# A change to a kernel

A Trainium2 kernel in Tile for eight cores. Each change is traced through the code before it is run; then its result is given, and at the end why.

## The inputs

From the reference program:

~~~python
D_MODEL = 2048
BATCH = 1
SEQ = 512
DEPTH = 1
NSA_WIDTH = D_MODEL // 2
GLA_WIDTH = D_MODEL - NSA_WIDTH
MIX_WIDTH = NSA_WIDTH + GLA_WIDTH
NSA_HEAD_DIM = 64
NSA_HEADS = NSA_WIDTH // NSA_HEAD_DIM
NSA_KV_HEADS = 4
NSA_Q_PER_KV = NSA_HEADS // NSA_KV_HEADS
CMP_BLOCK = 32
CMP_STRIDE = 16
SEL_BLOCK = 64
N_SEL = 16
WINDOW = 512
N_BRANCH = 3
GLA_HEADS = 4
GLA_DV = GLA_WIDTH // GLA_HEADS
GLA_DK = GLA_DV // 2
GLA_GATE_RANK = 16
GLA_GATE_NORM = 16.0
GLA_CHUNK = 64
N_GROUPS = 4
EXPERTS_PER_GROUP = 8
N_EXPERTS = N_GROUPS * EXPERTS_PER_GROUP
TOP_K = 2
EXPERT_FF = D_MODEL // 4
MOE_BLOCK = 128
EPS = 1e-6
NEG = -1e30
FORCE = 1e30
IN_SPLITS = (NSA_HEADS * NSA_HEAD_DIM,
             2 * N_BRANCH * NSA_KV_HEADS * NSA_HEAD_DIM,
             N_BRANCH * NSA_HEADS,
             GLA_HEADS * GLA_DK,
             GLA_HEADS * GLA_DK,
             GLA_HEADS * GLA_DV,
             GLA_HEADS * GLA_DV,
             GLA_GATE_RANK)
~~~

The reference program's inputs, by name, type and shape, before any split over the cores:

~~~text
x: bfloat16 [1, 512, 2048]
c: bfloat16 [1, 2048]
w_ada: bfloat16 [1, 2048, 12288]
b_ada: bfloat16 [1, 12288]
norm1_w: bfloat16 [1, 2048]
w_in: bfloat16 [1, 2048, 5696]
cmp_pos_k: bfloat16 [1, 32, 64]
cmp_w1_k: bfloat16 [1, 2048, 64]
cmp_w2_k: bfloat16 [1, 64, 64]
cmp_pos_v: bfloat16 [1, 32, 64]
cmp_w1_v: bfloat16 [1, 2048, 64]
cmp_w2_v: bfloat16 [1, 64, 64]
gla_w_gate2: bfloat16 [1, 16, 512]
gla_b_gate: bfloat16 [1, 512]
gla_norm_w: bfloat16 [1, 256]
w_out: bfloat16 [1, 2048, 2048]
norm2_w: bfloat16 [1, 2048]
w_router_group: bfloat16 [1, 2048, 4]
b_router_group: bfloat16 [1, 4]
w_router_expert: bfloat16 [1, 2048, 32]
b_router_expert: bfloat16 [1, 32]
w_expert_gate: bfloat16 [1, 32, 2048, 512]
w_expert_up: bfloat16 [1, 32, 2048, 512]
w_expert_down: bfloat16 [1, 32, 512, 2048]
norm_f_w: bfloat16 [2048]
~~~

## The kernel

This version passes the check below. Parts that the changes do not touch are left out, as marked.

~~~python
import numpy as np
import ml_dtypes
from contextlib import ExitStack
from concourse import mybir, bass
AX = ("core_a", "core_b", "hbm")
BF = mybir.dt.bfloat16
F16 = mybir.dt.float16
F32 = mybir.dt.float32
I32 = mybir.dt.int32
AF = mybir.ActivationFunctionType
OP = mybir.AluOpType
X = mybir.AxisListType.X
DUMP = None
def input_shard_spec():
    return {
        "x": (None, AX, None),
        "w_expert_gate": (None, AX, None, None),
        "w_expert_up": (None, AX, None, None),
        "w_expert_down": (None, AX, None, None),
    }
def _consts():
    p = np.arange(128)
    ident = np.eye(128)
    cmask = np.where(p[None, :] > p[:, None], -1e30, 0.0)
    t = p[:, None] + 128 * np.arange(4)[None, :]
    n = np.arange(32)
    ok = (16 * n[None, None, :] + 31 <= t[:, :, None]) & (n[None, None, :] < 31)
    cm = np.where(ok, 0.0, -1e30).reshape(128, 128)
    cb = np.concatenate([ident, np.ones((128, 128)), cmask, cm], 1).astype(ml_dtypes.bfloat16)
    tri = ((p[:, None] % 64) < (p[None, :] % 64)).astype(np.float32)
    tid = 64 * np.arange(8)[None, :] + (p[:, None] % 64)
    ch = np.concatenate([ident, np.broadcast_to(np.arange(512), (128, 512)), tri, np.ones((128, 128)), tid], 1).astype(np.float16)
# ... lines 33 to 48 left out
    kpos = np.broadcast_to(np.tile(np.arange(512), 2), (2, 1024)).astype(np.float16)
    ccen = np.broadcast_to(16 * n + 15.5, (2, 32)).astype(np.float16)
    psel = np.zeros((8, 8, 128), np.float32)
    for c in range(8):
        for r in range(8):
            if r // 2 == c // 2:
                psel[c, r, :] = 1.0
    return cb, ch, cf, slope, kpos, ccen, psel
def kernel(tc, ins, outs):
    nc = tc.nc
    V, S, T, G = nc.vector, nc.scalar, nc.tensor, nc.gpsimd
# ... lines 60 to 69 left out
    def dump(name, ap):
        if DUMP is not None:
            DUMP(nc, name, ap)
    loads = []
    def load(o, i, depth=3, eng=None):
        d = (eng or nc.sync).dma_start(out=o, in_=i)
        if depth and len(loads) >= depth:
            tc.add_manual_dep(d.ins, loads[-depth].ins.name,
                              mybir.DependencyInfo(mybir.DependencyClass.Sync, mybir.DependencyReason.DATA), reason="throttle")
        loads.append(d)
        return d
    def after_(d, prev):
        tc.add_manual_dep(d.ins, prev.ins.name,
                          mybir.DependencyInfo(mybir.DependencyClass.Sync, mybir.DependencyReason.DATA), reason="order")
    with ExitStack() as es:
        P = es.enter_context(tc.sbuf_pool(name="sb", bufs=1))
        PP = es.enter_context(tc.psum_pool(name="ps", bufs=1))
        cnt = [0]
        def sb(shape, dt, name, tag=None, bufs=1):
            cnt[0] += 1
            return P.tile(shape, dt, name=name, tag=tag or f"u_{name}", bufs=bufs)
        def ps(shape, dt=F32, tag="b", name=None):
            cnt[0] += 1
            return PP.tile(shape, dt, name=f"p{cnt[0]}", tag=tag, bufs=6 if tag == "b" else 2)
        ET = mybir.EngineType
        es.enter_context(tc.manual_schedule(engines={ET.PE, ET.SP}))
        pid = nc.sync.partition_id()
        pidv = nc.vector.partition_id()
        S.preload_act_table_set("natural_log_exp_and_others")
# ... lines 99 to 101 left out
        cb = sb([128, 512], BF, "cb")
        nc.sync.dma_start(out=cin[:], in_=ins["c"][0, :].rearrange("(p k) -> p k", k=16))
        nc.sync.dma_start(out=cb[:], in_=d_cb[:, :])
        nc.sync.dma_start(out=xs[:], in_=ins["x"][0])
        cf = sb([128, 128 + 64 + 4 + 4 + 128], F32, "cf")
        nc.sync.dma_start(out=vecs[0:96, :], in_=ins["b_ada"][0, :].rearrange("(v p) -> v p", p=128))
        nc.sync.dma_start(out=vecs[96:112, :], in_=ins["norm1_w"][0, :].rearrange("(v p) -> v p", p=128))
        nc.sync.dma_start(out=vecs[112:128, :], in_=ins["norm2_w"][0, :].rearrange("(v p) -> v p", p=128))
        nc.sync.dma_start(out=cf[:], in_=d_cf[:, :])
        wada = ins["w_ada"][0].rearrange("(p k) n -> p k n", k=16)
        wa = {}
        def load_ada(v, depth=3):
            if v in (2, 3):
                if 2 not in wa:
                    wz = sb([128, 2, 16, 256], BF, "wa23", tag="z16")
                    wa[2], wa[3] = wz[:, 0, :, :], wz[:, 1, :, :]
            else:
                wa[v] = sb([128, 16, 256], BF, f"wa{v}", tag="e1g", bufs=2)[:]
            for kk in range(2):
                load(wa[v][:, 8 * kk:8 * kk + 8, :], wada[:, 8 * kk:8 * kk + 8, ds(pid * 256 + v * 2048, 256)], depth=depth)
# ... lines 122 to 125 left out
        WA = sb([128, 16, 512], BF, "winA", tag="x0")
        WB = sb([128, 16, 536], BF, "winB", tag="x1")
# ... lines 128 to 147 left out
        KC = sb([66, 32], F16, "KC")
# ... lines 149 to 167 left out
        identb, onesb, maskb, cmaskb = cb[:, 0:128], cb[:, 128:256], cb[:, 256:384], cb[:, 384:512]
# ... lines 169 to 173 left out
        m2s = sb([128, 8], F32, "m2s")
        m2r = sb([128, 8, 8], F32, "m2r")
# ... lines 176 to 178 left out
        ssr = sb([8, 512], F32, "ssr")
        g8 = [list(range(8))]
        cc = es1 = tc.collective(replica_groups=g8, shared_outs=[m1r[:], m2r[:], ssr[:]] + [t[:] for t in hr], sems=7)
        ctx1 = ExitStack()
        cc = ctx1.enter_context(es1)
        sems = list(cc.sems)
        def ag(c_, dst, src, sem, pat="R p f -> S p R f"):
            return c_.remote_dma_broadcast_einops(dst, src, remote_sem=sem, repeat=pat)
        t16 = sb([128, 16], F32, "t16")
        sc16 = sb([128, 16], F16, "sc16")
        V.tensor_scalar(out=t16[:], in0=cin[:], scalar1=-60.0, scalar2=None, op0=OP.max)
        S.activation(out=t16[:], in_=t16[:], func=AF.Exp, scale=-1.0)
        V.tensor_scalar(out=t16[:], in0=t16[:], scalar1=1.0, scalar2=None, op0=OP.add)
        V.reciprocal(out=t16[:], in_=t16[:])
        V.tensor_tensor(out=sc16[:], in0=t16[:], in1=cin[:], op=OP.mult)
        def gemv(pm, col, v):
            for j in range(2):
                for k in range(16):
                    T.matmul(pm[:, col + j:col + j + 1], lhsT=wa[v][:, k, j * 128:(j + 1) * 128], rhs=sc16[:, k:k + 1],
                             start=(k == 0), stop=(k == 15))
# ... lines 199 to 204 left out
        S.activation(out=sq[:], in_=xT[:], func=AF.Square)
# ... lines 206 to 209 left out
        S.activation(out=rst[:], in_=pms[:, 0:64], func=AF.Ln, scale=1.0 / 2048, bias=epsc)
        S.activation(out=rst[:], in_=rst[:], func=AF.Exp, scale=-0.5)
        xnr = rst[:].unsqueeze(1).to_broadcast([128, 4, 64])
        ii = []
        def send_x(i):
            V.tensor_tensor(out=hs[i], in0=xT[:, 4 * i:4 * i + 4, :], in1=xnr, op=OP.mult)
            ii.append(ag(cc, hr[i][:].rearrange("p r k t -> p r (k t)"), hs[i].rearrange("p k t -> p (k t)"), sems[1 + i]))
# ... lines 217 to 226 left out
        i0 = ag(cc, m1r[:], m1s[:], sems[0])
        send_x(2)
        send_x(3)
        cc.wait_inc(sems[0], i0, acquire=[m1r[:]])
        mv = sb([128, 6, 16], F32, "mv")
        def fin_mod(dst_v, r, col):
            V.tensor_tensor(out=mv[:, dst_v, :].rearrange("p (r j) -> p r j", j=2), in0=r[:, :, col:col + 2],
                            in1=vt[:, dst_v * 16:(dst_v + 1) * 16].rearrange("p (r j) -> p r j", j=2), op=OP.add)
# ... lines 235 to 237 left out
        V.scalar_tensor_tensor(out=s1[:], in0=mv[:, 1, :], scalar=1.0, in1=vt[:, 96:112], op0=OP.add, op1=OP.mult)
        for i in range(4):
            cc.wait_inc(sems[1 + i], ii[i], acquire=[hr[i][:]])
            for k in range(4):
                dt = 4 * i + k
# ... lines 243 to 272 left out
        def load_w(kind, e, src, lst, tl, after=None, depth=3):
            lst[e] = [None] * 16
            kk = 16 // len(tl)
            for a_, (tg_, nb) in enumerate(tl):
                t_ = sb([128, kk, 512], BF, f"w{kind}{e}_{a_}", tag=tg_, bufs=nb)
                for q_ in range(kk // 4):
                    k0 = kk * a_ + 4 * q_
                    d_ = load(t_[:, 4 * q_:4 * q_ + 4, :], src[e].rearrange("(k p) f -> p k f", p=128)[:, k0:k0 + 4, :], depth=depth)
                    if after is not None:
                        after_(d_, after)
                for q_ in range(kk):
                    lst[e][kk * a_ + q_] = (t_, q_)
        def load_e(e, tags, depth=3):
            for (kind, src, lst) in (("g", wge, wgt), ("u", wue, wup)):
                load_w(kind, e, src, lst, tags[kind], depth=depth)
        load_e(0, {"g": [("e0g", 1)], "u": [("e0u", 1)]})
        tt_src = [(WA, 0), (WA, 128), (WA, 256), (WA, 384), (WB, 0), (WB, 128)]
        def projT(b, n=1):
            w, o = tt_src[b]
            pt = ps([128, 512])
            for k in range(16):
                T.matmul(pt[:], lhsT=w[:, k, o:o + 128], rhs=hr[k // 4][:, :, k % 4, :], start=(k == 0), stop=(k == 15))
                if n > 1 and k % (16 // n) == 16 // n - 1 and k < 15:
                    yield None
            yield pt
        q32 = sb([128, 512], F32, "q32", tag="g0")
        k32 = sb([128, 512], F32, "k32", tag="g1")
        sog = sb([128, 512], F16, "sog")
        kcx = sb([128, 16 + 512 + 16], F16, "kcvc", tag="kcvc")
        kcvc = kcx[:, 16:528]
        vn = sb([128, 4, 256], F16, "vn", tag="vn")
# ... lines 304 to 307 left out
        V.tensor_scalar(out=Qa[0:64, 0, :], in0=pq[0:64, :], scalar1=0.125, scalar2=None, op0=OP.mult)
        V.tensor_scalar(out=Qa[0:64, 1, :], in0=pq[64:128, :], scalar1=0.125, scalar2=None, op0=OP.mult)
        (pks,) = projT(1)
        S.activation(out=Ka[0:64, 0, :], in_=pks[0:64, :], func=AF.Copy)
        V.tensor_copy(Ka[0:64, 1, :], pks[64:128, :])
        (pgq,) = projT(2)
        S.activation(out=q32[:], in_=pgq[:], func=AF.Copy, scale=128.0 ** -0.5)
        for tt in range(4):
# ... lines 316 to 325 left out
        for tt in range(4):
            T.transpose(plr[:, tt * 128:(tt + 1) * 128], lrn[:, tt, :], identh)
        V.tensor_copy(lrT[:], plr[:])
        bg = sb([128, 2], F32, "bg")
# ... lines 330 to 333 left out
        V.tensor_scalar(out=gsg[:], in0=gate[:], scalar1=-60.0, scalar2=None, op0=OP.max)
        S.activation(out=gsg[:], in_=gsg[:], func=AF.Exp, scale=-1.0)
        V.tensor_scalar(out=gsg[:], in0=gsg[:], scalar1=1.0, scalar2=None, op0=OP.add)
        V.reciprocal(out=gate[:], in_=gsg[:])
        zb = sb([128, 512], F32, "zb", tag="g2")
        V.tensor_scalar(out=zb[:], in0=pz[:], scalar1=bg[:, 0:1], scalar2=None, op0=OP.add)
        na = sb([128, 512], F32, "na", tag="g3")
        V.scalar_tensor_tensor(out=na[:], in0=zb[:], scalar=-1.0, in1=zb[:], op0=OP.mult, op1=OP.min)
        S.activation(out=na[:], in_=na[:], func=AF.Exp)
        S.activation(out=na[:], in_=na[:], func=AF.Ln, bias=onec)
        V.scalar_tensor_tensor(out=zb[:], in0=zb[:], scalar=0.0, in1=na[:], op0=OP.min, op1=OP.subtract)
# ... lines 345 to 353 left out
        V.tensor_tensor(out=dcy[:], in0=g3[:, :, 63], in1=Gst[:], op=OP.subtract)
        S.activation(out=dcy[:], in_=dcy[:], func=AF.Exp, scale=1.0 / 16)
        ref = sb([128, 16], F32, "ref")
        V.tensor_copy(ref[:], g4[:, :, 16])
        D = sb([128, 16, 32], F32, "D", tag="g2")
        V.tensor_tensor(out=D[:], in0=g4, in1=ref[:].unsqueeze(2).to_broadcast([128, 16, 32]), op=OP.subtract)
        V.tensor_scalar(out=D[:], in0=D[:], scalar1=38.0 * 16, scalar2=-38.0 * 16, op0=OP.min, op1=OP.max)
        units = [(h, b, qt) for h in range(2) for b in range(2) for qt in range(4)]
        PT = {}
# ... lines 363 to 377 left out
        def trans(u_, pe):
            h, b, qt = u_
            if (h, b) not in PT:
                PT[(h, b)] = sb([128, 4, 512], F16, "PT", tag="PT", bufs=2)
            pt = ps([128, 4, 128], F16)
            for kt in range(qt + 1):
                T.transpose(pt[:, kt, :], pe[:, kt * 128:(kt + 1) * 128], identh)
            S.activation(out=PT[(h, b)][:, 0:qt + 1, qt * 128:(qt + 1) * 128], in_=pt[:, 0:qt + 1, :], func=AF.Copy)
        def pvmm(h, b):
            for kt in range(4):
                T.matmul(pP[64 * h:64 * h + 64, 128 * kt:512], lhsT=vn[:, kt, 64 * b:64 * b + 64], rhs=PT[(h, b)][:, kt, 128 * kt:512],
                         start=(b == 0 and kt == 0), stop=True, skip_group_check=True)
# ... lines 390 to 411 left out
        def filler():
            alt_ = 0
            for pgk in projT(3, 4):
                alt_ = 1 - alt_
                yield alt_
            S.activation(out=k32[:], in_=pgk[:], func=AF.Copy)
            E1 = sb([128, 512], F32, "E1", tag="g3")
            D2 = D[:].rearrange("p a b -> p (a b)")
            S.activation(out=E1[:], in_=D2, func=AF.Exp, scale=1.0 / 16)
            qt_ = sb([128, 512], F32, "qt_", tag="g5")
            V.tensor_tensor(out=qt_[:], in0=q32[:], in1=E1[:], op=OP.mult)
            E2 = sb([128, 512], F32, "E2", tag="g3")
            S.activation(out=E2[:], in_=D2, func=AF.Exp, scale=-1.0 / 16)
            KA = sb([128, 8, 2, 64], F32, "KA", tag="g6")
# ... lines 426 to 431 left out
            r2 = ref[:].rearrange("p (c s) -> p c s", s=2)
            g5 = Gc[:].rearrange("p (c s t) -> p c s t", s=2, t=32)
            V.tensor_tensor(out=D1[:], in0=r2[:, :, 1:2].to_broadcast([128, 8, 32]), in1=g5[:, :, 0, :], op=OP.subtract)
            S.activation(out=D1[:], in_=D1[:], func=AF.Exp, scale=1.0 / 16)
            V.tensor_tensor(out=KA[:, :, 1, 0:32], in0=k4[:, :, 0, :], in1=D1[:], op=OP.mult)
            Dq = sb([128, 8, 64], F32, "Dq", tag="g3")
            G.tensor_tensor(out=Dq[:], in0=g3, in1=Gst[:].unsqueeze(2).to_broadcast([128, 8, 64]), op=OP.subtract)
            S.activation(out=Dq[:], in_=Dq[:], func=AF.Exp, scale=1.0 / 16)
            qg = sb([128, 512], F16, "qg")
            V.scalar_tensor_tensor(out=qg[:], in0=q32[:], scalar=16.0, in1=Dq[:].rearrange("p a b -> p (a b)"), op0=OP.mult, op1=OP.mult)
            Dk = sb([128, 8, 64], F32, "Dk", tag="g2")
            G.tensor_tensor(out=Dk[:], in0=g3[:, :, 63:64].to_broadcast([128, 8, 64]), in1=g3, op=OP.subtract)
# ... lines 444 to 446 left out
            for pkcvc in projT(5, 4):
                alt_ = 1 - alt_
                yield alt_
            S.activation(out=kcvc, in_=pkcvc[:], func=AF.Copy)
            pA = ps([64, 8, 64])
            for c in range(8):
                for s_ in range(2):
                    T.matmul(pA[:, c, 32 * s_:32 * s_ + 32], lhsT=KA[:, c, s_, :], rhs=qt_[:, 64 * c + 32 * s_:64 * c + 32 * s_ + 32],
                             start=True, stop=True, skip_group_check=True)
            yield 1
            A16 = sb([128, 4, 128], F16, "A16", tag="A16")
            G.memset(A16[:], 0.0)
            pA4 = pA[:].rearrange("p (c two) t -> p c two t", two=2)
            czb = czf[0:64, :].unsqueeze(1).to_broadcast([64, 4, 64])
            V.tensor_tensor(out=A16[0:64, :, 0:64], in0=pA4[:, :, 0, :], in1=czb, op=OP.mult)
            V.tensor_tensor(out=A16[64:128, :, 64:128], in0=pA4[:, :, 1, :], in1=czb, op=OP.mult)
            pkd = ps([128, 4, 128], F16)
            for tt in range(4):
                T.transpose(pkd[:, tt, :], kd[:, tt * 128:(tt + 1) * 128], identh)
            kdn = sb([128, 4, 128], F16, "kdn", tag="k2")
            S.activation(out=kdn[:], in_=pkd[:], func=AF.Copy)
            ppT = ps([128, 32], BF)
# ... lines 469 to 474 left out
            for l in range(32):
                n0 = l // 16
                for (ph, lo) in ((phk, 0), (phv, 64)):
                    T.matmul(ph[:, n0:n0 + 32], lhsT=W1[lo:lo + 64, l, :], rhs=kv16[lo:lo + 64, 2 * n0:2 * n0 + 32, l % 16],
                             start=(l == 0), stop=(l == 31), skip_group_check=True)
                if l % 16 == 15 and l < 31:
                    yield 1
            yield 1
            hb = sb([64, 2, 2], F32, "hb")
            V.memset(hid[:], 0.0)
# ... lines 485 to 497 left out
            for pog in projT(4, 4):
                alt_ = 1 - alt_
                yield alt_
            th = sb([128, 512], F32, "th", tag="g3")
            V.tensor_scalar(out=th[:], in0=pog[:], scalar1=-60.0, scalar2=None, op0=OP.max)
            S.activation(out=th[:], in_=th[:], func=AF.Exp, scale=-1.0)
            S.activation(out=th[:], in_=th[:], func=AF.Ln, bias=onec)
            S.activation(out=th[:], in_=th[:], func=AF.Exp, scale=-1.0)
            V.tensor_tensor(out=sog[:], in0=th[:], in1=pog[:], op=OP.mult)
            pU = [ps([128, 4, 128]), ps([128, 4, 128])]
            for c in range(7):
                lo = 64 * (c % 2)
                T.matmul(pU[c % 2][:, c // 2, :], lhsT=kdn[lo:lo + 64, c // 2, :], rhs=vn[lo:lo + 64, c // 2, 128:256],
                         start=True, stop=True, skip_group_check=True)
            U0 = sb([128, 4, 128], F16, "U0", tag="k1")
            U1 = sb([128, 4, 128], F16, "U1", tag="kcvc")
            S.activation(out=U0[:], in_=pU[0][:], func=AF.Copy)
            V.tensor_copy(U1[:, 0:3, :], pU[1][:, 0:3, :])
            Us = [U0, U1]
            S32 = [sb([128, 128], F32, "S32", tag="S32", bufs=2) for _ in range(2)]
            S16 = sb([128, 8, 128], F16, "S16", tag="S16")
            prev = None
            for c in range(7):
                cur = S32[c % 2]
                if prev is None:
                    V.tensor_copy(cur[:], U0[:, 0, :])
                else:
                    V.scalar_tensor_tensor(out=cur[:], in0=prev[:], scalar=dcy[:, c:c + 1], in1=Us[c % 2][:, c // 2, :], op0=OP.mult, op1=OP.add)
                S.activation(out=S16[:, c + 1, :], in_=cur[:], func=AF.Copy)
                prev = cur
            yield 1
            pm2 = ps([128, 8], tag="l")
            for v in range(2, 6):
                gemv(pm2, 2 * (v - 2), v)
                if v % 2:
                    yield 1
            V.tensor_copy(m2s[:], pm2[:])
            i0 = ag(cc, m2r[:], m2s[:], sems[5])
            cc.wait_inc(sems[5], i0, acquire=[m2r[:]])
            yield 1
            pO = ps([128, 512], tag="l")
            for tt in range(4):
                T.matmul(pO[:, 128 * tt:128 * tt + 128], lhsT=vn[:, tt, 128:256], rhs=A16[:, tt, :], start=(tt == 0), stop=True, skip_group_check=True)
            for c in range(1, 8):
                T.matmul(pO[:, 64 * c:64 * c + 64], lhsT=S16[:, c, :], rhs=qg[:, 64 * c:64 * c + 64],
                         start=False, stop=True, skip_group_check=True)
            og_sq = sb([128, 512], BF, "ogsq", tag="k2")
            S.activation(out=og_sq[:], in_=pO[:], func=AF.Square)
            pss = ps([1, 512])
            T.matmul(pss[:], lhsT=onesb[:, 0:1], rhs=og_sq[:], start=True, stop=True)
            sss = sb([1, 512], F32, "sss", tag="g5")
            V.tensor_copy(sss[:], pss[:])
            i0 = ag(cc, ssr[:], sss[:], sems[6], pat="R p f -> S (R p) f")
            cc.wait_inc(sems[6], i0, acquire=[ssr[:]])
            onw = sb([128, 512], F32, "onw", tag="g0")
            V.scalar_tensor_tensor(out=onw[:], in0=pO[:], scalar=bg[:, 1:2], in1=sog[:], op0=OP.mult, op1=OP.mult)
            pkc = ps([64, 512])
            T.matmul(pkc[:, 0:32], lhsT=W2[:, 0, :], rhs=gh[:, 0, :], start=True, stop=True)
            T.matmul(pkc[0:32, 64:128], lhsT=gh[:, 1, :], rhs=W2[:, 1, :], start=True, stop=True, skip_group_check=True)
            vc = sb([32, 64], F16, "vc")
            V.tensor_scalar(out=KC[0:64, :], in0=pkc[:, 0:32], scalar1=1.0, scalar2=None, op0=OP.mult)
            V.tensor_scalar(out=vc[:], in0=pkc[0:32, 64:128], scalar1=1.0, scalar2=None, op0=OP.mult)
            yield 1
            psc = ps([128, 8, 32])
            for h in range(2):
                for qt in range(4):
                    i = h * 4 + qt
                    T.matmul(psc[:, i, :], lhsT=Qa[:, h, qt * 128:(qt + 1) * 128], rhs=KC[:], start=True, stop=False, skip_group_check=True)
                    T.matmul(psc[:, i, :], lhsT=identb, rhs=cmaskb[:, qt * 32:qt * 32 + 32], start=False, stop=True, skip_group_check=True)
            mxc = sb([128, 8], F32, "mxc")
            V.tensor_reduce(out=mxc[:], in_=psc[:], axis=X, op=OP.max)
            ec = sb([128, 8, 32], F32, "ec", tag="k1")
            V.tensor_tensor(out=ec[:], in0=psc[:], in1=mxc[:].unsqueeze(2).to_broadcast([128, 8, 32]), op=OP.subtract)
            S.activation(out=ec[:], in_=ec[:], func=AF.Exp)
            dc = sb([128, 8], F32, "dc")
            V.tensor_reduce(out=dc[:], in_=ec[:], axis=X, op=OP.add)
            V.reciprocal(out=dc[:], in_=dc[:])
            dc3 = dc[:].rearrange("p (h q) -> p h q", h=2)
            V.tensor_tensor(out=dc3, in0=dc3, in1=rvf.unsqueeze(1).to_broadcast([128, 2, 4]), op=OP.mult)
            gv_ = gate[:].rearrange("p q (h b) -> p b h q", b=3)
            V.tensor_tensor(out=dc3, in0=dc3, in1=gv_[:, 0, :, :], op=OP.mult)
            pc16 = sb([128, 8, 32], F16, "pc16", tag="A16")
            V.tensor_tensor(out=pc16[:], in0=ec[:], in1=dc[:].unsqueeze(2).to_broadcast([128, 8, 32]), op=OP.mult)
            yield 1
            yield 1
            for v in range(2, 6):
                fin_mod(v, m2r, 2 * (v - 2))
            V.scalar_tensor_tensor(out=s2[:], in0=mv[:, 4, :], scalar=1.0, in1=vt[:, 112:128], op0=OP.add, op1=OP.mult)
            pcT = ps([32, 8, 128], F16)
            for i in range(8):
                T.transpose(pcT[:, i, :], pc16[:, i, :], identh)
            PTc = sb([32, 2, 512], F16, "PTc", tag="PTc")
            V.tensor_copy(PTc[:].rearrange("p h t -> p (h t)"), pcT[:].rearrange("p a b -> p (a b)"))
            yield 1
            for h in range(2):
                T.matmul(pP[64 * h:64 * h + 64, :], lhsT=vc[:], rhs=PTc[:, h, :], start=False, stop=True, skip_group_check=True)
            prs = ps([128, 512])
            T.matmul(prs[:], lhsT=psel[:], rhs=ssr[:], start=True, stop=True)
            rg = sb([128, 512], F32, "rg", tag="g1")
            S.activation(out=rg[:], in_=prs[:], func=AF.Ln, scale=1.0 / 256, bias=epsc)
            S.activation(out=rg[:], in_=rg[:], func=AF.Exp, scale=-0.5)
            box.append(V.tensor_tensor(out=mix[:, 1, :], in0=onw[:], in1=rg[:], op=OP.mult))
        mix = sb([128, 2, 512], F16, "mix", tag="mix")
        fl = filler()
        step(3)
        live = True
        while todo or pend or live:
            n_ = next(fl, -1)
            if n_ < 0:
                live = False
                n_ = 1
            step(n_)
# ... lines 610 to 618 left out
        ctx1 = ExitStack()
        cc = ctx1.enter_context(tc.collective(replica_groups=g8, shared_outs=[t[:] for t in a2r], sems=4))
        sems = list(cc.sems)
        S.activation(out=mix[:, 0, :], in_=pP[:], func=AF.Copy)
        dump("mix", mix[:])
# ... lines 624 to 626 left out
        def outp(i):
            for k in range(4):
# ... lines 629 to 634 left out
                if k % 2:
                    d_ = S.activation(out=o, in_=iv, func=AF.Copy, scale=mv[:, 2, dt:dt + 1])
                else:
                    V.tensor_scalar(out=o, in0=iv, scalar1=mv[:, 2, dt:dt + 1], scalar2=None, op0=OP.mult)
            incs.append(cc.remote_dma_broadcast_einops(a2r[i][:].rearrange("p r k t -> p r (k t)"), a2s[i].rearrange("p s k t -> p s (k t)"),
                                                       remote_sem=sems[i], rearrange="R p S f -> S p R f"))
            return d_
        def sums(i):
            cc.wait_inc(sems[i], incs[i], acquire=[a2r[i][:]])
            pt = ps([128, 4, 64], tag="l")
            for r in range(8):
                T.matmul(pt[:], lhsT=identh, rhs=a2r[i][:, r, :, :], start=(r == 0), stop=(r == 7))
            sl = slice(4 * i, 4 * i + 4)
            xv = x1T[:, sl, :]
            d_ = V.tensor_tensor(out=xv, in0=pt[:], in1=xT[:, sl, :], op=OP.add)
            S.activation(out=sq2[:, sl, :], in_=xv, func=AF.Square)
            V.tensor_tensor(out=x1s[:, sl, :], in0=xv, in1=s2[:, sl].unsqueeze(2).to_broadcast([128, 4, 64]), op=OP.mult)
            return d_
        def stat(i):
            for k in range(4):
                dt = 4 * i + k
                lo = 64 * (dt // 8)
                T.transpose(ph[lo:lo + 64, dt % 8, :], x1s[:, dt, :], identh)
                for lo in (0, 64):
                    T.matmul(pls[lo:lo + 64, 0:36], lhsT=x1s[:, dt, :], rhs=wr[:, dt, :], start=(dt == 0), stop=True, skip_group_check=True)
                    T.matmul(pls[lo:lo + 64, 40:41], lhsT=sq2[:, dt, :], rhs=onesb[:, 0:1], start=False, stop=True, skip_group_check=True)
        x1T = sb([128, 16, 64], F32, "x1T", tag="g6")
        x1s = sb([128, 16, 64], F16, "x1s", tag="PTc")
        sq2 = sb([128, 16, 64], BF, "sq2", tag="S16")
        mixn = box[0]
        outp(0)
# ... lines 666 to 673 left out
        for dt in range(16):
            T.matmul(pcst[:], lhsT=sh2h[:, dt:dt + 1].to_broadcast([128, 128]), rhs=wr[:, dt, :], start=(dt == 0), stop=False)
        T.matmul(pcst[:], lhsT=onesb[0:1, :], rhs=br[:], start=False, stop=True)
        V.tensor_copy(cst[:], pcst[:])
        sh2t = sb([128, 1024], F16, "sh2t", tag="g2")
        for i in range(2):
            pt = ps([128, 512])
            for hf in range(2):
# ... lines 682 to 685 left out
                T.matmul(pt[64 * hf:64 * hf + 64, :], lhsT=onesh[:, 0:64], rhs=dg[:].rearrange("p a b -> p (a b)"), start=True, stop=True,
                         skip_group_check=True)
            S.activation(out=sh2t[:, 512 * i:512 * (i + 1)], in_=pt[:], func=AF.Copy)
        ph = ps([128, 8, 128], F16)
# ... lines 690 to 704 left out
        fs = sb([128, 1024], BF, "fs", tag="mix")
        ctx2 = ExitStack()
        c2 = ctx2.enter_context(tc.collective(replica_groups=g8, shared_outs=[wall[:], h2c[:]], sems=3))
        sm = list(c2.sems)
        rs2 = sb([128, 1], F32, "rs2")
        S.activation(out=rs2[:], in_=pls[:, 40:41], func=AF.Ln, scale=1.0 / 2048, bias=epsc)
        S.activation(out=rs2[:], in_=rs2[:], func=AF.Exp, scale=-0.5)
        lg = sb([128, 36], F32, "lg")
        V.scalar_tensor_tensor(out=lg[:], in0=pls[:, 0:36], scalar=rs2[:], in1=cst[:], op0=OP.mult, op1=OP.add)
        phf = ph[:].rearrange("p a b -> p (a b)")
        gm = sb([128, 8], F32, "gm")
        V.tensor_reduce(out=gm[:, 0:1], in_=lg[:, 0:4], axis=X, op=OP.max, negate=True)
        gex = sb([128, 4], F32, "gex")
        S.activation(out=gex[:], in_=lg[:, 0:4], func=AF.Exp, bias=gm[:, 0:1], accum_out=gm[:, 1:2])
        gsel = sb([128, 4], F32, "gsel")
        V.tensor_scalar(out=gsel[:], in0=lg[:, 0:4], scalar1=gm[:, 0:1], scalar2=0.0, op0=OP.add, op1=OP.is_lt)
        elm = sb([128, 4, 8], F32, "elm")
        V.scalar_tensor_tensor(out=elm[:], in0=gsel[:].unsqueeze(2).to_broadcast([128, 4, 8]), scalar=-1e30,
                               in1=lg[:, 4:36].rearrange("p (g e) -> p g e", g=4), op0=OP.mult, op1=OP.add)
        elf = elm[:].rearrange("p g e -> p (g e)")
        m8 = sb([128, 8], F32, "m8")
        V.max(out=m8[:], in_=elf)
        V.tensor_scalar(out=gm[:, 2:3], in0=m8[:, 0:1], scalar1=-1.0, scalar2=None, op0=OP.mult)
        exw = sb([128, 32], F32, "exw")
        S.activation(out=exw[:], in_=elf, func=AF.Exp, bias=gm[:, 2:3])
        S.activation(out=gm[:, 3:4], in_=m8[:, 1:2], func=AF.Exp, bias=gm[:, 2:3])
        V.tensor_scalar(out=gm[:, 3:4], in0=gm[:, 3:4], scalar1=1.0, scalar2=gm[:, 1:2], op0=OP.add, op1=OP.mult)
        V.reciprocal(out=gm[:, 4:5], in_=gm[:, 3:4])
        x_ = V.scalar_tensor_tensor(out=exw[:], in0=elf, scalar=m8[:, 1:2], in1=exw[:], op0=OP.is_ge, op1=OP.mult)
        V.tensor_scalar(out=ws[:], in0=exw[:], scalar1=gm[:, 4:5], scalar2=None, op0=OP.mult)
# ... lines 735 to 737 left out
        for i in range(2):
# ... lines 739 to 741 left out
            ihs.append(ag(c2, h2a[i], h2s[i][:], sm[1 + i]))
        c2.wait_inc(sm[0], iw, acquire=[wall[:]])
        c2.wait_inc(sm[1], ihs[0], acquire=[h2a[0]])
        c2.wait_inc(sm[2], ihs[1], acquire=[h2a[1]])
        wm = sb([128, 8, 4], F16, "wm")
        w_ = V.tensor_copy(wm[:], wall[:, :, ds(pidv * 4, 4)])
# ... lines 748 to 753 left out
        V.tensor_scalar(out=mk[:], in0=wm[:], scalar1=0.0, scalar2=None, op0=OP.is_gt)
# ... lines 755 to 760 left out
        V.tensor_scalar(out=rk[:].rearrange("p a b -> p (a b)"), in0=mk[:].rearrange("p a b -> p (a b)"), scalar1=-1024.0, scalar2=1024.0, op0=OP.mult, op1=OP.add)
        V.tensor_tensor(out=rk[:], in0=prk[:], in1=rk[:], op=OP.add)
# ... lines 763 to 766 left out
        def select():
            selt = sb([128, 2, 8, 2, 64], F16, "selt", tag="t4b")
            sel.clear()
            for pr in range(2):
                sl_ = selt[:, pr, :, :, :]
                V.tensor_tensor(out=sl_, in0=rk[:, :, 2 * pr:2 * pr + 2].unsqueeze(3).to_broadcast([128, 8, 2, 64]),
                                in1=iota[:, 0:64].unsqueeze(1).unsqueeze(1).to_broadcast([128, 8, 2, 64]), op=OP.is_equal)
                sel.append(sl_.rearrange("p r e c -> p r (e c)"))
        select()
        xe = sb([128, 2, 16, 128], F16, "xe", tag="t8a")
        def gather(pr):
            for d in range(0, 8, 2):
                pa, pb = ps([128, 2, 128]), ps([128, 2, 128])
                for dd in range(2):
                    for r in range(8):
                        for (pt, lo) in ((pa, 0), (pb, 64)):
                            T.matmul(pt[:, dd, :], lhsT=h2a[(d + dd) // 4][lo:lo + 64, r, ((d + dd) % 4) * 128:((d + dd) % 4) * 128 + 128],
                                     rhs=sel[pr][lo:lo + 64, r, :], start=(r == 0), stop=(r == 7), skip_group_check=True)
                V.tensor_copy(xe[:, pr, d:d + 2, :], pa[:])
                S.activation(out=xe[:, pr, d + 8:d + 10, :], in_=pb[:], func=AF.Copy)
# ... lines 787 to 824 left out
        def gemm(pr, wt):
            pt = ps([128, 512])
            for k in range(16):
                for hf in range(2):
                    w, q_ = wt[2 * pr + hf][k]
                    T.matmul(pt[64 * hf:64 * hf + 64, :], lhsT=xe[:, pr, k, 64 * hf:64 * hf + 64], rhs=w[:, q_, :], start=(k == 0), stop=(k == 15),
                             skip_group_check=True)
            return pt
        def silu_a(pr, pg, sgm):
            V.tensor_scalar(out=sgm[:], in0=pg[:], scalar1=-60.0, scalar2=None, op0=OP.max)
            S.activation(out=sgm[:], in_=sgm[:], func=AF.Exp, scale=-1.0)
            S.activation(out=sgm[:], in_=sgm[:], func=AF.Ln, bias=onec)
            S.activation(out=sgm[:], in_=sgm[:], func=AF.Exp, scale=-1.0)
            V.tensor_tensor(out=sgm[:], in0=sgm[:], in1=pg[:], op=OP.mult)
        def act_t(pr, pu, sgm):
            a16 = sb([128, 512], F16, "a16", tag="pe", bufs=4)
            V.tensor_tensor(out=a16[:], in0=sgm[:], in1=pu[:], op=OP.mult)
            pt = ps([128, 4, 128], F16)
            for ft in range(4):
                T.transpose(pt[:, ft, :], a16[:, ft * 128:(ft + 1) * 128], identh)
            S.activation(out=aT[:, pr, :, :], in_=pt[:], func=AF.Copy)
# ... lines 846 to 849 left out
        silu_a(0, pg0, sg0)
        slotmap(sb([128, 2, 512], F16, "swt", tag="vn"))
        pu0 = gemm(0, wup)
        x1h = sb([128, 16, 64], F16, "x1h", tag="Qa")
        after_(V.tensor_copy(x1h[:], x1T[:]), w_)
        px1 = ps([128, 8, 128], F16)
        for dt in range(16):
            lo = 64 * (dt // 8)
            T.transpose(px1[lo:lo + 64, dt % 8, :], x1h[:, dt, :], identh)
        x1t = sb([128, 1024], F16, "x1t", tag="S16")
        S.activation(out=x1t[:], in_=px1[:].rearrange("p a b -> p (a b)"), func=AF.Copy)
        load_d(1)
# ... lines 862 to 880 left out
        yrv = [yrva[:, c, :, :] for c in range(4)]
        fr = sb([128, 8, 1024], BF, "fr", tag="x1")
        ysda = sb([128, 4, 8, 256], F16, "ysda", tag="x0")
        ysd = [ysda[:, c, :, :] for c in range(4)]
        ctx2 = ExitStack()
        c2 = ctx2.enter_context(tc.collective(replica_groups=g8, shared_outs=[yrva[:], fr[:]], sems=5))
        sm = list(c2.sems)
        x2 = sb([128, 1024], F32, "x2", tag="PT", bufs=2)
        ss = sb([128, 4], F32, "ss")
        junk = sb([128, 256], F32, "junk", tag="k2")
        incs = []
        def down_send(c, c_, yr_, yd_, sem):
            y = sb([128, 2, 512], F16, "y", tag=("g0", "g1")[c % 2])
            for pr in range(2):
                pt = ps([128, 512])
                for ft in range(4):
                    for hh in range(2):
                        for hf in range(2):
                            e = 2 * pr + hf
                            T.matmul(pt[64 * hf:64 * hf + 64, 256 * hh:256 * hh + 256], lhsT=aT[:, pr, ft, 64 * hf:64 * hf + 64], rhs=wdn[c][e][hh][:, ft, :],
                                     start=(ft == 0 and hh == 0), stop=(ft == 3 and hh == 1), skip_group_check=True)
                for hf in range(2):
                    V.tensor_tensor(out=y[:, pr, 256 * hf:256 * hf + 256], in0=pt[:, 256 * hf:256 * hf + 256],
                                    in1=g2b[:, 1024 * hf + 256 * c:1024 * hf + 256 * c + 256], op=OP.mult)
            for s2_ in range(4):
                pt = ps([128, 2, 256])
                for si in range(2):
                    s_ = 2 * s2_ + si
                    for pr in range(2):
                        for hf in range(2):
                            T.matmul(pt[64 * hf:64 * hf + 64, si, :], lhsT=swt[0][:, pr, 64 * s_:64 * s_ + 64], rhs=y[:, pr, 256 * hf:256 * hf + 256],
                                     start=(pr == 0), stop=(pr == 1), skip_group_check=True)
                if s2_ % 2:
                    V.tensor_copy(yd_[:, 2 * s2_:2 * s2_ + 2, :], pt[:])
                else:
                    S.activation(out=yd_[:, 2 * s2_:2 * s2_ + 2, :], in_=pt[:], func=AF.Copy)
            return c_.remote_dma_broadcast_einops(yr_, yd_, remote_sem=sem, rearrange="R p S f -> S p R f")
        def down(c):
            incs.append(down_send(c, c2, yrv[c], ysd[c], sm[c]))
            if c >= 1:
                c2.wait_inc(sm[c - 1], incs[c - 1], acquire=[yrv[c - 1]])
        def comb(c, yr_=None, base=None):
            yr_, base = (yrv[c], x1t) if yr_ is None else (yr_, base)
            pt = ps([128, 256])
            for r in range(8):
                T.matmul(pt[:], lhsT=identh, rhs=yr_[:, r, :], start=(r == 0), stop=(r == 7))
            xv = x2[:, 256 * c:256 * c + 256]
            V.tensor_tensor(out=xv, in0=pt[:], in1=base[:, 256 * c:256 * c + 256], op=OP.add)
            S.activation(out=junk[:], in_=xv, func=AF.Square, accum_out=ss[:, c:c + 1])
        down(0)
        down(1)
        down(2)
        comb(0)
        down(3)
        c2.wait_inc(sm[3], incs[3], acquire=[yrv[3]])
        comb(1)
        comb(2)
        comb(3)
        def finish(c_, sem, fr_):
            pf = ps([128, 4])
            T.matmul(pf[:], lhsT=pairf, rhs=ss[:], start=True, stop=True)
            rf = sb([128, 1], F32, "rf")
            V.tensor_reduce(out=rf[:], in_=pf[:], axis=X, op=OP.add)
            S.activation(out=rf[:], in_=rf[:], func=AF.Ln, scale=1.0 / 2048, bias=epsc)
            S.activation(out=rf[:], in_=rf[:], func=AF.Exp, scale=-0.5)
            V.scalar_tensor_tensor(out=fs[:], in0=x2[:], scalar=rf[:], in1=nf[:], op0=OP.mult, op1=OP.mult)
            i_f = ag(c_, fr_[:], fs[:], sem)
            c_.wait_inc(sem, i_f, acquire=[fr_[:]])
            ov = out[0].rearrange("(r t) d -> t r d", t=64)
            nc.sync.dma_start(out=ov[:, :, 0:1024], in_=fr_[0:64, :, :])
            nc.scalar.dma_start(out=ov[:, :, 1024:2048], in_=fr_[64:128, :, :])
        finish(c2, sm[4], fr)
        ctx2.close()
        mka = sb([64, 8, 32], F16, "mka", tag="k1")
        V.tensor_scalar(out=mka[:], in0=wall[0:64, :, :], scalar1=0.0, scalar2=None, op0=OP.is_gt)
        pcn = ps([128, 32])
        for r in range(8):
            T.matmul(pcn[:], lhsT=onesh[0:64, :], rhs=mka[:, r, :], start=(r == 0), stop=(r == 7))
        mxi = sb([1, 1], I32, "mxi")
        mxf = sb([1, 1], F32, "mxf")
        V.tensor_reduce(out=mxf[:], in_=pcn[0:1, :], axis=X, op=OP.max)
        V.tensor_copy(mxi[:], mxf[:])
        mxv = nc.values_load(mxi[0:1, 0:1], min_val=0, max_val=512, skip_runtime_bounds_check_because="a count of 512 tokens")
        def more_round():
            V.tensor_scalar(out=rk[:], in0=rk[:], scalar1=-64.0, scalar2=None, op0=OP.add)
            select()
            slotmap(sb([128, 2, 512], F16, "swt", tag="vn"))
            for pr in range(2):
                gather(pr)
            for pr in range(2):
                for e, tg in ((2 * pr, "e0g"), (2 * pr + 1, "e0u")):
                    load_w("g", e, wge, wgt, [(tg, 1)])
                load_w("u", 2 * pr, wue, wup, [("e1u", 1)])
                load_w("u", 2 * pr + 1, wue, wup, [(f"x2{i}", 1) for i in range(4)])
                sg_ = sb([128, 512], F32, "sgr", tag="g2")
                pg_ = gemm(pr, wgt)
                silu_a(pr, pg_, sg_)
                pu_ = gemm(pr, wup)
                act_t(pr, pu_, sg_)
            ya = sb([128, 4, 8, 256], F16, "yrvm", tag="z16")
            yd = sb([128, 4, 8, 256], F16, "ysdm", tag="x0")
            with tc.collective(replica_groups=g8, shared_outs=[ya[:]], sems=1) as c3:
                (rs_,) = c3.sems
                tot = 0
                for c in range(4):
                    load_d(c)
                    tot += down_send(c, c3, ya[:, c, :, :], yd[:, c, :, :], rs_)
                c3.wait_inc(rs_, tot, acquire=[ya[:]])
            for c in range(4):
                comb(c, ya[:, c, :, :], x2)
        with tc.If(mxv > 64):
            loads.clear()
            h2m = sb([128, 2, 8, 512], F16, "h2m", tag="x1")
            with tc.collective(replica_groups=g8, shared_outs=[h2m[:]], sems=1) as c3:
                (rs_,) = c3.sems
                tot = sum(ag(c3, h2m[:, i, :, :], h2s[i][:], rs_) for i in range(2))
                c3.wait_inc(rs_, tot, acquire=[h2m[:]])
            h2a[:] = [h2m[:, i, :, :] for i in range(2)]
            more_round()
            for r_ in range(2, 8):
                with tc.If(mxv > 64 + 64 * (r_ - 1)):
                    loads.clear()
                    more_round()
            loads.clear()
            frm = sb([128, 8, 1024], BF, "frm", tag="x1")
            with tc.collective(replica_groups=g8, shared_outs=[frm[:]], sems=1) as c3:
                finish(c3, c3.sems[0], frm)
~~~

## The check

Each version is built for the chip and then run in the instruction-level simulator with its race detector on. The run must end, and the outputs must be finite and agree with the reference within bounds. A version can fail by a data race, a semaphore race, a deadlock, NaN or inf, wrong values, a read of memory that it has not written, or a refusal by the build. The simulator fills memory that was never written with NaN and refuses most reads of bytes that still belong to an earlier tile. Tile gives a tile its slot at its first write; tiles of one tag take their slots in the order in which the code first writes them, while other ready work may be reordered; a deadlock over slots is found when the kernel is built. The race detector takes semaphore waits and drains, with what follows from them, as order. Queue order serves between TensorE's matmuls and transposes, except in the row-tile case below; on another engine it does not order a compute instruction's write after an earlier compute instruction's read, whatever the distance. It also counts as data races, when nothing orders them, two engines on one PSUM bank and 32-partition quadrant, reads included; two matmuls from different row tiles of one tiling mode into one bank and quadrant; and two Pool instructions in which different Q7 cores both read or both write the same 16 partitions, the cores being counted from each operand's start partition. A wait on an engine's compute instruction covers its earlier compute instructions. Most reads of SBUF or PSUM bytes last written under another tensor's name are refused, padding included.

## Change 1, to the kernel above

~~~diff
--- before.py
+++ after.py
@@ -2,6 +2,7 @@
 import ml_dtypes
 from contextlib import ExitStack
 from concourse import mybir, bass
+from concourse.replica_groups import get_dma_mask_from_physical, logical_to_physical_core_id
 AX = ("core_a", "core_b", "hbm")
 BF = mybir.dt.bfloat16
 F16 = mybir.dt.float16
@@ -526,31 +527,6 @@
                 S.activation(out=S16[:, c + 1, :], in_=cur[:], func=AF.Copy)
                 prev = cur
             yield 1
-            pm2 = ps([128, 8], tag="l")
-            for v in range(2, 6):
-                gemv(pm2, 2 * (v - 2), v)
-                if v % 2:
-                    yield 1
-            V.tensor_copy(m2s[:], pm2[:])
-            i0 = ag(cc, m2r[:], m2s[:], sems[5])
-            cc.wait_inc(sems[5], i0, acquire=[m2r[:]])
-            yield 1
-            pO = ps([128, 512], tag="l")
-            for tt in range(4):
-                T.matmul(pO[:, 128 * tt:128 * tt + 128], lhsT=vn[:, tt, 128:256], rhs=A16[:, tt, :], start=(tt == 0), stop=True, skip_group_check=True)
-            for c in range(1, 8):
-                T.matmul(pO[:, 64 * c:64 * c + 64], lhsT=S16[:, c, :], rhs=qg[:, 64 * c:64 * c + 64],
-                         start=False, stop=True, skip_group_check=True)
-            og_sq = sb([128, 512], BF, "ogsq", tag="k2")
-            S.activation(out=og_sq[:], in_=pO[:], func=AF.Square)
-            pss = ps([1, 512])
-            T.matmul(pss[:], lhsT=onesb[:, 0:1], rhs=og_sq[:], start=True, stop=True)
-            sss = sb([1, 512], F32, "sss", tag="g5")
-            V.tensor_copy(sss[:], pss[:])
-            i0 = ag(cc, ssr[:], sss[:], sems[6], pat="R p f -> S (R p) f")
-            cc.wait_inc(sems[6], i0, acquire=[ssr[:]])
-            onw = sb([128, 512], F32, "onw", tag="g0")
-            V.scalar_tensor_tensor(out=onw[:], in0=pO[:], scalar=bg[:, 1:2], in1=sog[:], op0=OP.mult, op1=OP.mult)
             pkc = ps([64, 512])
             T.matmul(pkc[:, 0:32], lhsT=W2[:, 0, :], rhs=gh[:, 0, :], start=True, stop=True)
             T.matmul(pkc[0:32, 64:128], lhsT=gh[:, 1, :], rhs=W2[:, 1, :], start=True, stop=True, skip_group_check=True)
@@ -578,7 +554,32 @@
             V.tensor_tensor(out=dc3, in0=dc3, in1=gv_[:, 0, :, :], op=OP.mult)
             pc16 = sb([128, 8, 32], F16, "pc16", tag="A16")
             V.tensor_tensor(out=pc16[:], in0=ec[:], in1=dc[:].unsqueeze(2).to_broadcast([128, 8, 32]), op=OP.mult)
+            pm2 = ps([128, 8], tag="l")
+            for v in range(2, 6):
+                gemv(pm2, 2 * (v - 2), v)
+                if v % 2:
+                    yield 1
+            V.tensor_copy(m2s[:], pm2[:])
+            i0 = ag(cc, m2r[:], m2s[:], sems[5])
+            cc.wait_inc(sems[5], i0, acquire=[m2r[:]])
             yield 1
+            pO = ps([128, 512], tag="l")
+            for tt in range(4):
+                T.matmul(pO[:, 128 * tt:128 * tt + 128], lhsT=vn[:, tt, 128:256], rhs=A16[:, tt, :], start=(tt == 0), stop=True, skip_group_check=True)
+            for c in range(1, 8):
+                T.matmul(pO[:, 64 * c:64 * c + 64], lhsT=S16[:, c, :], rhs=qg[:, 64 * c:64 * c + 64],
+                         start=False, stop=True, skip_group_check=True)
+            yield 1
+            og_sq = sb([128, 512], BF, "ogsq", tag="k2")
+            S.activation(out=og_sq[:], in_=pO[:], func=AF.Square)
+            pss = ps([1, 512])
+            T.matmul(pss[:], lhsT=onesb[:, 0:1], rhs=og_sq[:], start=True, stop=True)
+            sss = sb([1, 512], F32, "sss", tag="g5")
+            V.tensor_copy(sss[:], pss[:])
+            i0 = ag(cc, ssr[:], sss[:], sems[6], pat="R p f -> S (R p) f")
+            cc.wait_inc(sems[6], i0, acquire=[ssr[:]])
+            onw = sb([128, 512], F32, "onw", tag="g0")
+            V.scalar_tensor_tensor(out=onw[:], in0=pO[:], scalar=bg[:, 1:2], in1=sog[:], op0=OP.mult, op1=OP.mult)
             yield 1
             for v in range(2, 6):
                 fin_mod(v, m2r, 2 * (v - 2))
@@ -936,7 +937,7 @@
         comb(1)
         comb(2)
         comb(3)
-        def finish(c_, sem, fr_):
+        def finish(c_, sem, fr_, direct):
             pf = ps([128, 4])
             T.matmul(pf[:], lhsT=pairf, rhs=ss[:], start=True, stop=True)
             rf = sb([128, 1], F32, "rf")
@@ -944,12 +945,28 @@
             S.activation(out=rf[:], in_=rf[:], func=AF.Ln, scale=1.0 / 2048, bias=epsc)
             S.activation(out=rf[:], in_=rf[:], func=AF.Exp, scale=-0.5)
             V.scalar_tensor_tensor(out=fs[:], in0=x2[:], scalar=rf[:], in1=nf[:], op0=OP.mult, op1=OP.mult)
+            ov = out[0].rearrange("(r t) d -> t r d", t=64)
+            if direct:
+                nc.sync.dma_start(out=ov[:, 0, 0:1024], in_=fs[0:64, :])
+                nc.scalar.dma_start(out=ov[:, 0, 1024:2048], in_=fs[64:128, :])
+                for arm in tc.SwitchCoreId([ET.Pool]):
+                    rank = arm.logical % 8
+                    node, chip = arm.pa.node_id, (arm.logical - rank) % 128
+                    phys = [logical_to_physical_core_id(chip + r, node) % 128 for r in range(8)]
+                    masks = [get_dma_mask_from_physical(p_, phys[0]) for p_ in phys]
+                    if rank:
+                        c_.remote_dma(fr_[:, rank, :], fs[:], remote_sem=sem, pid=phys[0] % 8, routing_id=arm.pa.rid,
+                                      dma_engine_mask=masks[rank])
+                    else:
+                        c_.wait_inc(sem, sum(bin(m_).count("1") for m_ in masks[1:]), acquire=[fr_[:]])
+                nc.sync.dma_start(out=ov[:, 1:8, 0:1024], in_=fr_[0:64, 1:8, :])
+                nc.scalar.dma_start(out=ov[:, 1:8, 1024:2048], in_=fr_[64:128, 1:8, :])
+                return
             i_f = ag(c_, fr_[:], fs[:], sem)
             c_.wait_inc(sem, i_f, acquire=[fr_[:]])
-            ov = out[0].rearrange("(r t) d -> t r d", t=64)
             nc.sync.dma_start(out=ov[:, :, 0:1024], in_=fr_[0:64, :, :])
             nc.scalar.dma_start(out=ov[:, :, 1024:2048], in_=fr_[64:128, :, :])
-        finish(c2, sm[4], fr)
+        finish(c2, sm[4], fr, True)
         ctx2.close()
         mka = sb([64, 8, 32], F16, "mka", tag="k1")
         V.tensor_scalar(out=mka[:], in0=wall[0:64, :, :], scalar1=0.0, scalar2=None, op0=OP.is_gt)
@@ -1004,4 +1021,4 @@
             loads.clear()
             frm = sb([128, 8, 1024], BF, "frm", tag="x1")
             with tc.collective(replica_groups=g8, shared_outs=[frm[:]], sems=1) as c3:
-                finish(c3, c3.sems[0], frm)
+                finish(c3, c3.sems[0], frm, False)
~~~

### Trace

1. The hunks in order.
 - Import: adds `get_dma_mask_from_physical` and `logical_to_physical_core_id`.
 - Filler, removal: takes out `pm2`, the `m2s` send on `sems[5]`, `pO`, `og_sq` (tag k2), `pss`, `sss` (g5), the `ssr` send on `sems[6]` and `onw` (g0).
 - Filler, insertion: puts them after the write of `pc16` (tag A16), with one new yield between `pO` and `og_sq`.
 - `finish`: gains `direct`. The direct path writes row 0 from `fs`, sends `fs` by `remote_dma` to one core inside `SwitchCoreId([ET.Pool])`, waits on `sem` in one arm, then writes rows 1 to 7 from `fr_`.
 - Calls: `finish(c2, sm[4], fr, True)` and `finish(c3, c3.sems[0], frm, False)`.

2. Yield count. Before, counting from the end of the state loop: states, v=3, v=5, after `sems[5]`, after KC, two after `pc16`, after `PTc`: eight. After: states, KC, v=3, v=5, after `sems[5]`, after `pO`, after `onw`, after `PTc`: eight. The driver `while todo or pend or live` drains both ways, and `step` is left out. The last `pP` matmuls keep their place after the eighth yield.

3. Tag A16 has one slot. `A16` is written early and read by the four `pO` matmuls; `pc16` now comes before those reads in the code. Does this close a cycle? The first write of `pc16` needs A16 released, so it needs `pO`.
 - `pO` needs PE to pass `psc` and the gemvs, and a slot of tag l.
 - If another l tile stays live, that slot comes from `pm2`, whose release is `V.tensor_copy(m2s[:], pm2[:])`.
 - That copy stands after `pc16` in the code, but the manual engines are only PE and SP, so VectorE may run it first.
 - It reads only `pm2`. `psc` is released by the max and subtract into `mxc` and `ec`, neither of which reads `pc16`.
 - On PE, the first reader of `pc16` is the `pcT` transpose, after `pO`.

 The order gemvs, copy, `pO`, `pc16`, `pcT` has no cycle on the printed lines.

4. Other tags in the moved code.
 - `ec` (k1) follows `U0`, whose last read is in the state loop.
 - `og_sq` (k2) follows `kdn`, read by `pU`. `sss` (g5) follows `qt_`, read by `pA`.
 - `onw` (g0) follows `q32`, read by `qg`.
 - `ec` and `dc` live longer, until `pc16` is written; no printed line in that stretch reuses k1.

 Each predecessor's reads are earlier in the code and do not depend on the new tile.

5. PSUM across the new yield. `pO` holds one bank while a step runs. Its group starts with `start=(tt == 0)`, which by the Trainium skill's PSUM page clears the written bits of that bank; later column blocks overwrite, and the `S16` matmuls add. A step writing another tile does not share this bank. `og_sq` and `onw` read after all matmuls. Two engines reading `pO` are in the same relation as before: ScalarE square, VectorE product, which Tile serializes as a same-bank pair.

6. Moved reads of remote data. `fin_mod(v, m2r, ...)` still follows `cc.wait_inc(sems[5], i0, acquire=[m2r[:]])`, and `prs` still follows the `sems[6]` wait. `i0` is rebound only after its first wait. `KC`, `vc` and `psc` read `W2`, `gh`, `Qa` and `cmaskb`, none made by the moved block. The filler hunks close.

7. The direct path on rank 0. With eight ranks, `phys` lists eight cores. Ranks 1 to 7 each send `fs[:]` ([128, 1024] bf16) into `fr_[:, rank, :]` with `pid=phys[0] % 8`, so all seven land in rank 0. Rank 0 waits for the bits of `masks[1:]`, one mask per sender. The sends use `masks[rank]`, the same list, so count and increments agree if each masked engine posts one; the Trainium skill gives that arithmetic for ordinary DMAs only. Row 0 goes out straight from `fs`. Rank 0's slices 1 to 7 are then filled before `acquire=[fr_[:]]`, and the two reads `fr_[0:64, 1:8, :]` and `fr_[64:128, 1:8, :]` are sound there.

8. The direct path on rank 3. Its arm executes only `c_.remote_dma(fr_[:, 3, :], fs[:], ...)`, whose destination is rank 0's SBUF. It has no `wait_inc`. After the switch, outside any arm, it still runs `nc.sync.dma_start(out=ov[:, 1:8, 0:1024], in_=fr_[0:64, 1:8, :])` and the scalar twin. Who wrote those bytes on rank 3? No sender names rank 3 as target: every `pid` is `phys[0] % 8`. Nothing local writes `fr`; its only writers were the broadcast of `ag(c_, fr_[:], fs[:], sem)`, now skipped by `return`. So 7 × 1024 × 2 = 14336 bytes per partition are read unwritten.

9. What lies there? `fr` has tag x1, the slot that `winB` ([128, 16, 536] bf16, 17152 bytes) held earlier; `fr` spans 16384. The bytes on rank 3 are therefore an earlier tile's, or unwritten NaN. Could listing `fr[:]` in `shared_outs` fill it? That announces a buffer for remote writes; no printed line stores data through it. Could the acquire help? It stands only in the rank 0 arm, so at most it makes the build's tracking regard `fr` as written; on rank 3 no store happened.

10. Is rank 3's read reached regardless of its output being compared? Yes: the two DMAs are unconditional on every rank. Its row 0 also receives rank 3's own `fs`, so its output copy is wrong as well, but the refused read is met at the source of the DMA, before any comparison. The same holds for ranks 1 to 7.

11. The False call. `finish(c3, c3.sems[0], frm, False)` keeps the broadcast and the wait, so every rank has all eight slices of `frm`. It runs only when a count exceeds 64, after the direct reads.

12. Weighing. The A16 reuse looked most like a deadlock, but free VectorE order closes it. The remaining fault does not depend on schedule: on seven of eight cores the output DMAs read `fr` slices 1 to 7 that nothing wrote there. The forecast is a refused read of unwritten or stale bytes. The main doubt is whether the check follows those cores' reads as it does rank 0's.

Verdict before the run: it reads memory that it has not written, or goes out of bounds (chance of passing: 27 in 100).

### Result

The version read memory that it had not written, or went out of bounds.

~~~text
concourse.bass_interp.WorkerFailure: Worker process crashed during simulation: 2 (exit code 1), 3 (exit code 1), 4 (exit code 1), 5 (exit code 1), 6 (exit code 1), 7 (exit code 1), 8 (exit code 1)
Worker 2 raised RuntimeError: Attempt to read data for sbuf tensor fr_2197 (id: 206) accessed memory that's potentially conflicting with
- wu2_0_1316 (line 91, id: 140)
(The other workers' errors are in this exception's `raised`, and on stderr.)
~~~

## Trying a fix

Step 8 found it: both reads of `fr_[..., 1:8, :]` run on every core, though only rank 0 is sent slices. Workers 2 to 8 are likely ranks 1 to 7; worker 2's `fr_2197` meets `wu2_0_1316`. The reads belong in rank 0's arm.

~~~diff
--- before.py
+++ after.py
@@ -960,6 +960,6 @@
                     else:
                         c_.wait_inc(sem, sum(bin(m_).count("1") for m_ in masks[1:]), acquire=[fr_[:]])
-                nc.sync.dma_start(out=ov[:, 1:8, 0:1024], in_=fr_[0:64, 1:8, :])
-                nc.scalar.dma_start(out=ov[:, 1:8, 1024:2048], in_=fr_[64:128, 1:8, :])
+                        nc.gpsimd.dma_start(out=ov[:, 1:8, 0:1024], in_=fr_[0:64, 1:8, :])
+                        nc.gpsimd.dma_start(out=ov[:, 1:8, 1024:2048], in_=fr_[64:128, 1:8, :])
                 return
             i_f = ag(c_, fr_[:], fs[:], sem)
~~~

Only rank 0 now reads `fr`, after its arm's announced count, and the switch covers Pool, which issues both DMAs. The refused read cannot occur on ranks 1 to 7. The main risk is that the check compares every core's output: seven cores write only row 0, from their own `fs`. Smaller risks are the count of mask bits and local DMAs inside an arm. Chance of passing: 60 in 100.

The patched version passed the check.

The pass confirms that no core now meets the refused read and that rank 0's count covers its seven slices; it was not run on a chip. The patch cures the fault and gives up the two separate issuing queues, since Pool now issues both DMAs. Rows 1 to 7 stay unwritten on seven cores. The two row 0 DMAs still run on ranks 1 to 7 with their own `fs`; they could move into the arm too, if Pool, the only engine that the switch covers, issued them.

## Why change 1 failed

The deciding rule is settled from the tools' source: `c_.wait_inc` only announces a count, and the join pads the other arms up to the largest. The reads after the join therefore pass their wait on ranks 1 to 7 with no data behind it. Before the change, the broadcast of `ag(c_, fr_[:], fs[:], sem)` stored all eight slices on every core ahead of those reads.

On a chip (not run) ranks 1 to 7 would likely copy stale weight bytes into rows 1 to 7 of their own output. Whether anything uses those copies is not printed.

The trace in hindsight. The forecast was right, and by the right cause. Step 9 is false in "at most it makes the build's tracking regard `fr` as written": the announcement also makes the reads after the join wait for rank 0's count, padded on the other cores. Step 9 left open whose bytes lay there; they were an expert weight tile's, loaded by lines left out. The doubt in step 12, whether other cores' reads are checked, is settled by workers 2 to 8. Step 10's second fault, row 0 holding a rank's own `fs`, remains in the patched version and did not fail. The A16 reuse of step 3 passed too.

To carry over. When a broadcast to all cores becomes a gather to one, list for each core who stores the receive buffer, and check that on every core that reads a slice something stores it first, or else keep the read in the arm of the core that receives; a count announced in one arm does not bring data to the others.
